# A change to a kernel

A Trainium2 kernel in Tile. Each change is traced through the code before it is run; then its result is given, and at the end why.

## The inputs

From the reference program:

~~~python
D_MODEL = 1024
BATCH = 1
SEQ = 1024
DEPTH = 1
D_PLE = 256
D_MIX = 2 * D_MODEL
D_SSM = D_MIX // 2
D_CONF = D_MIX - D_SSM
SSM_HEAD_DIM = 64
SSM_HEADS = D_SSM // SSM_HEAD_DIM
SSM_GROUPS = 2
SSM_HPG = SSM_HEADS // SSM_GROUPS
SSM_STATE = 128
SSM_CONV_K = 4
CHUNK = 128
CONF_K = 31
LN_EPS = 1e-5
RMS_EPS = 1e-5
COLS = (D_SSM,
        D_SSM,
        SSM_GROUPS * SSM_STATE,
        SSM_GROUPS * SSM_STATE,
        SSM_HEADS,
        2 * D_CONF,
        D_CONF)
D_IN_PROJ = sum(COLS)
SPLITS = tuple(int(s) for s in np.cumsum(COLS)[:-1])
DEEPNORM_ALPHA = (2.0 * DEPTH) ** 0.25
DEEPNORM_BETA = (8.0 * DEPTH) ** -0.25
kernel_name = "hybrid_ssd_conformer_deepnorm_block"
_first_inputs = setup_inputs
_narrow_inputs = setup_inputs
~~~

The reference program's inputs, by name, type and shape:

~~~text
x: float32 [1, 1024, 1024]
p: float32 [1, 1, 1024, 256]
ln_emb_g: float32 [1024]
ln_emb_b: float32 [1024]
w_in: float32 [1, 1024, 5648]
ssm_conv_w: float32 [1, 4, 1536]
ssm_conv_b: float32 [1, 1536]
dt_bias: float32 [1, 16]
a_log: float32 [1, 16]
d_skip: float32 [1, 16]
ssm_norm_g: float32 [1, 1024]
b_glu: float32 [1, 2048]
conf_conv_w: float32 [1, 31, 1024]
conf_conv_b: float32 [1, 1024]
conf_ln_g: float32 [1, 1024]
conf_ln_b: float32 [1, 1024]
w_out: float32 [1, 2048, 1024]
b_out: float32 [1, 1024]
ln1_g: float32 [1, 1024]
ln1_b: float32 [1, 1024]
w_ple_gate: float32 [1, 1024, 1024]
w_ple_proj: float32 [1, 256, 1024]
ln2_g: float32 [1, 1024]
ln2_b: float32 [1, 1024]
~~~

## The kernel

This version passes the check below. Parts that the changes do not touch are left out, as marked.

~~~python
from contextlib import ExitStack
import concourse.bass as bass
import concourse.tile as tile
from concourse import bass_utils, mybir
from concourse.masks import make_identity
from concourse._compat import with_exitstack
F32 = mybir.dt.float32
F32R = mybir.dt.float32r
AF = mybir.ActivationFunctionType
ALU = mybir.AluOpType
PSUM = bass.MemoryType.PSUM
P = 128
L = 1024
D = 1024
NK = 8
NT = 8
HEADS = 16
HD = 64
KC = 31
ALPHA = 2.0 ** 0.25
EPS = 1e-5
NEG = -1.0e30
VEC = {}
_o = 0
for _n, _w in (("lng", 8), ("lnb", 8), ("bglu", 16), ("ccw", 8 * KC), ("ccb", 8), ("clg", 8), ("clb", 8),
               ("scw", 48), ("scb", 12), ("dsk", 8), ("sng", 8)):
    VEC[_n] = _o
    _o += _w
NVEC = _o
ROWS = ["ln_emb_g", "ln_emb_b", "b_out", "ln1_g", "ln1_b", "ln2_g", "ln2_b"]
POOL_CONV = (1, 5)
# ... lines 32 to 58 stand in the diff
    wk = ctx.enter_context(tc.tile_pool(name="wk", bufs=2))
    pp = ctx.enter_context(tc.tile_pool(name="pp", bufs=1, space=PSUM))
    ple_d = [tc.dram_tile([P, D], F32, name=f"ple_d{t}") for t in range(NT)]
    ha_d = [tc.dram_tile([P, D], F32, name=f"ha_d{t}") for t in range(NT)]
    y_d = [tc.dram_tile([P, NK, P], F32, name=f"y_d{t}") for t in range(NT)]
    mix_d = tc.dram_tile([NT, P, NK, P], F32, name="mix_d")
    xbc_d = tc.dram_tile([NT, P, 12, P], F32, name="xbc_d")
    z_d = tc.dram_tile([NT, P, NK, P], F32, name="z_d")
    acs_d = tc.dram_tile([P, P], F32, name="acs_d")
    ea_d = tc.dram_tile([P, P], F32, name="ea_d")
    BUFS = {"gt": 4, "xd": 2, "u": 2, "ha": 3, "y": 2, "xb": 2, "st": 1}
    SIZE = {"u": KC - 1 + L, "xb": 12 * P}
    def work(name, tag, n=L):
        return wk.tile([P, SIZE.get(tag, L)], F32, name=name, tag=tag, bufs=BUFS[tag])[:, 0:n]
    def slabs(a, n=NK):
        return a.rearrange("p (k l) -> p k l", k=n)
    def bank(name):
        return pp.tile([P, 512], F32, name=name, tag="s", bufs=3)
    def obank(name):
        return pp.tile([P, 512], F32, name=name, tag="o", bufs=2)
    def bbank(name):
        return pp.tile([P, 512], F32, name=name, tag="b")
    def pair(name):
        return pp.tile([P, L], F32, name=name, tag="cv")
    vc = const.tile([P, NVEC], F32, name="vc")
    def v(name, i=0, n=1):
        return vc[:, VEC[name] + i:VEC[name] + i + n]
    ident = const.tile([P, P], F32, name="ident")
    make_identity(nc, ident)
    ones = const.tile([P, P], F32, name="ones")
    pool.memset(ones, 1.0)
# ... lines 90 to 95 left out
    tri = const.tile([P, P], F32, name="tri")
    pool.affine_select(out=tri, in_=ones, pattern=[[1, P]], compare_op=ALU.is_ge, fill=0.0, base=0, channel_multiplier=-1)
    fold = const.tile([P, HEADS], F32, name="fold")
    pool.tensor_tensor(out=fold, in0=ident[:, 0:HEADS], in1=ident[:, HEADS:2 * HEADS], op=ALU.add)
    pool.tensor_tensor(out=fold, in0=fold, in1=ident[:, 2 * HEADS:3 * HEADS], op=ALU.add)
    hb = const.tile([P, 16], F32, name="hb")
    dtok = const.tile([P, P], F32, name="dtok")
    nacs = const.tile([P, P], F32, name="nacs")
    dec = const.tile([P, P], F32, name="dec")
    cdec = const.tile([P, P], F32, name="cdec")
    def split(src, h, l, leng):
        act.copy(out=h.bitcast(F32R), in_=src)
        leng.tensor_tensor(out=l.bitcast(F32R), in0=src, in1=h, op=ALU.subtract)
    def three(ps, lh, ll, rh, rl, first, last):
        mm(ps, lhsT=ll, rhs=rh, start=first, stop=False)
        mm(ps, lhsT=lh, rhs=rl, start=False, stop=False)
        mm(ps, lhsT=lh, rhs=rh, start=False, stop=last)
    def small(name, n):
        return wk.tile([P, n], F32, name=name, tag=name)
    def rstd_of(var, n, tag, eng):
        ve = small("ve" + tag, n)
        eng.tensor_scalar(out=ve, in0=var, scalar1=EPS, scalar2=None, op0=ALU.add)
        rs = small("rs" + tag, n)
        pool.tensor_tensor(out=rs, in0=ve, in1=mhalf[:, 0:n], op=ALU.pow)
        return rs
    def moments(src, tag):
        st = wk.tile([P, 2, 6], F32, name="st" + tag, tag="st" + tag)
        for i in range(2):
            dve.bn_stats(out=st[:, i, :], in_=src[:, i * 512:(i + 1) * 512])
        mv = small("mv" + tag, 2)
        dve.bn_aggr(out=mv, in_=st)
        return mv[:, 0:1], rstd_of(mv[:, 1:2], 1, tag, dve)
    def area(name, tag):
        return regA.tile([P, L], F32, name=name, tag=tag, bufs={"W": 8, "E": 4, "M": 4}[tag])
    hH = [area(f"hH{k}", "W") for k in range(NK)]
    hL = [area(f"hL{k}", "E" if k < 4 else "M") for k in range(NK)]
    xts = [regB.tile([P, D], F32, name="xt", tag="B1") for t in range(NT)]
    def embed_load(t0, t1):
        for t in range(t0, t1):
            sync.dma_start(out=xts[t], in_=x[t * P:(t + 1) * P, :])
# ... lines 136 to 143 stand in the diff
        if k % 4 == 2:
# ... lines 145 to 157 stand in the diff
        dve.tensor_tensor(out=hL[k][:, hs].bitcast(F32R), in0=ps, in1=hH[k][:, hs], op=ALU.subtract)
    def weights_load(ct):
        raw, wh, wl = (regB.tile([P, NK, P], F32, name=n, tag="B2") for n in ("wraw", "wh", "wl"))
        sync.dma_start(out=raw, in_=win[ct])
        return raw, wh, wl
    def weights(ct, loaded=None):
        raw, wh, wl = loaded or weights_load(ct)
        split(raw, wh, wl, pool)
        return wh.bitcast(F32R), wl.bitcast(F32R)
    def inproj(ct, evac, halves=(0, 1), w=None):
        wh, wl = w or weights(ct)
        for half in halves:
            hs = slice(half * 512, half * 512 + 512)
            ps = bank("ps1")
            for k in range(NK):
                three(ps, wh[:, k, :], wl[:, k, :], hH[k][:, hs].bitcast(F32R), hL[k][:, hs].bitcast(F32R), k == 0, k == NK - 1)
            evac(hs, ps)
    def by_chunk(a):
        return a.rearrange("p (t l) -> p t l", l=P)
    def residual():
        ag, abb, bob = (work(n, "ha") for n in ("ag", "abb", "bob"))
        for i, tl in enumerate((ag, abb, bob)):
            sync.dma_start(out=tl, in_=rows[i:i + 1, :].broadcast_to([P, D]))
        for a in (ag, abb):
            tc.keep_in_program_order(pool.tensor_scalar(out=a, in0=a, scalar1=ALPHA, scalar2=0.0, op0=ALU.mult, op1=ALU.add))
        pool.tensor_tensor(out=abb, in0=abb, in1=bob, op=ALU.add)
        for t in range(NT):
            pool.tensor_tensor(out=xts[t], in0=xts[t], in1=ag, op=ALU.mult)
# ... lines 186 to 291 stand in the diff
        ga = work("ga", "gt")
        tb = work("tb", "gt")
        def eva(hs, ps):
            act.activation(out=ga[:, hs], in_=ps, func=AF.Identity, scale=0.5, bias=hb[:, j:j + 1])
        def evb(hs, ps):
            act.activation(out=tb[:, hs], in_=ps, func=AF.Tanh, scale=0.5, bias=hb[:, 8 + j:9 + j])
        if j == 0:
            opening(eva, evb)
        else:
            inproj(T_GA + j, eva)
            inproj(T_GB + j, evb)
        u = work("u", "u", KC - 1 + L)
        pad = pool.memset(u[:, 0:KC - 1], 0.0)
        if j == 0:
            tc.keep_in_program_order(pad)
        dve.scalar_tensor_tensor(out=u[:, KC - 1:], in0=tb, scalar=1.0, in1=ga, op0=ALU.add, op1=ALU.mult)
        acc = regB.tile([P, L], F32, name="acc", tag="B1")
        if j in POOL_CONV:
            act.activation(out=acc, in_=u[:, 0:L], func=AF.Identity, scale=v("ccw", j * KC), bias=v("ccb", j))
            for i in range(1, KC):
                pr = work("prod", "xd")
                act.activation(out=pr, in_=u[:, i:i + L], func=AF.Copy, scale=v("ccw", j * KC + i))
                pool.tensor_tensor(out=acc, in0=acc, in1=pr, op=ALU.add)
        else:
            pc = pair("pc")
            first_tap(FT31, pc, u[:, 0:L], v("ccw", j * KC), v("ccb", j))
            for i in range(1, KC):
                dve.scalar_tensor_tensor(out=pc if i + 1 < KC else acc, in0=u[:, i:i + L], scalar=v("ccw", j * KC + i), in1=pc, op0=ALU.mult, op1=ALU.add)
        accs.append(acc)
    def gate_tile(j, tag):
        cg = work("cg", tag)
        inproj(T_CG + j, lambda hs, ps: act.activation(out=cg[:, hs], in_=ps, func=AF.Silu))
        act.activation(out=accs[j], in_=accs[j], func=AF.Silu, scale=v("clg", j), bias=v("clb", j))
        dve.tensor_tensor(out=accs[j], in0=accs[j], in1=cg, op=ALU.mult)
        sync.dma_start(out=mix_d[:, :, j, :].rearrange("t p l -> p t l"), in_=by_chunk(accs[j]))
    def dt_weights():
        t2 = wk.tile([P, 2 * P], F32, name="dt2", tag="cbm", bufs=1)
        raw = slabs(t2[:, 0:P])
        wh2 = slabs(wk.tile([P, 2 * P], F32, name="wh2", tag="btok"))
        sync.dma_start(out=raw, in_=wdt)
        hd = t2[:, P:P + 2 * HEADS].rearrange("p (a h) -> p a h", a=2)
        sync.dma_start(out=hd, in_=heads.unsqueeze(0).broadcast_to([P, 2, HEADS]))
        act.copy(out=wh2[:, :, 0:HEADS].bitcast(F32R), in_=raw)
        dve.tensor_tensor(out=wh2[:, :, HEADS:].bitcast(F32R), in0=raw, in1=wh2[:, :, 0:HEADS], op=ALU.subtract)
        return t2, hd, wh2
# ... lines 337 to 343 stand in the diff
            pl = bank("psl")
            for k in range(NK):
                mm(ps[0:2 * HEADS], lhsT=wh2[:, k, :].bitcast(F32R), rhs=hH[k][:, hs].bitcast(F32R), start=k == 0, stop=k == NK - 1)
                mm(pl[0:HEADS], lhsT=wh2[:, k, 0:HEADS].bitcast(F32R), rhs=hL[k][:, hs].bitcast(F32R), start=k == 0, stop=k == NK - 1)
            act.copy(out=dtr[0:2 * HEADS, hs], in_=ps[0:2 * HEADS])
            dve.tensor_copy(out=dtr[2 * HEADS:3 * HEADS, hs], in_=pl[0:HEADS])
        pst = obank("pstd")
        for t in range(NT):
            th = slice(t * HEADS, (t + 1) * HEADS)
            tk = slice(t * P, (t + 1) * P)
            mm(pst[:, th], lhsT=dtr[0:3 * HEADS, tk], rhs=fold[0:3 * HEADS], start=True, stop=True)
        vv, e, s, s2, q = (t1[:, i * P:(i + 1) * P] for i in range(5))
        def b3(a):
            return a.rearrange("p (t h) -> p t h", h=HEADS)
        def bh(a):
            return a.unsqueeze(1).broadcast_to([P, NT, HEADS])
        dve.tensor_tensor(out=b3(vv), in0=b3(pst[:, 0:P]), in1=bh(hd[:, 0, :]), op=ALU.add)
        dve.scalar_tensor_tensor(out=e, in0=vv, scalar=-1.0, in1=vv, op0=ALU.mult, op1=ALU.min)
        act.activation(out=e, in_=e, func=AF.Exp)
        dve.tensor_scalar(out=s, in0=e, scalar1=2.0, scalar2=None, op0=ALU.add)
        dve.reciprocal(out=s, in_=s)
        dve.tensor_tensor(out=s, in0=s, in1=e, op=ALU.mult)
        dve.tensor_tensor(out=s2, in0=s, in1=s, op=ALU.mult)
        dve.tensor_scalar(out=q, in0=s2, scalar1=1.0 / 17, scalar2=None, op0=ALU.mult)
        for n in (15, 13, 11, 9, 7, 5, 3):
            dve.scalar_tensor_tensor(out=q, in0=q, scalar=1.0 / n, in1=s2, op0=ALU.add, op1=ALU.mult)
        dve.scalar_tensor_tensor(out=q, in0=q, scalar=1.0, in1=s, op0=ALU.add, op1=ALU.mult)
        dve.tensor_scalar(out=q, in0=q, scalar1=2.0, scalar2=None, op0=ALU.mult)
        dve.scalar_tensor_tensor(out=dtok, in0=vv, scalar=0.0, in1=q, op0=ALU.max, op1=ALU.add)
        an = t2[:, P + 2 * HEADS:P + 3 * HEADS]
        act.activation(out=an, in_=hd[:, 1, :], func=AF.Exp)
        dve.scalar_tensor_tensor(out=b3(dec), in0=b3(dtok), scalar=-1.0, in1=bh(an), op0=ALU.mult, op1=ALU.mult)
    def decays():
        ar, er = (wk.tile([P, P], F32, name=n, tag="dg") for n in ("ar", "er"))
        psa = obank("psa")
        mm(psa[:, 0:P], lhsT=tri, rhs=dec, start=True, stop=True)
        mm(psa[:, P:2 * P], lhsT=ones, rhs=dec, start=True, stop=True)
        dve.tensor_scalar(out=nacs, in0=psa[:, 0:P], scalar1=-1.0, scalar2=None, op0=ALU.mult)
        dve.tensor_tensor(out=dec, in0=psa[:, P:2 * P], in1=nacs, op=ALU.add)
# ... lines 383 to 389 stand in the diff
        sync.dma_start(out=ea_d, in_=er)
    def xbc_tile(ct, i):
        xin = work("xin", "xb", 3 + L)
        pool.memset(xin[:, 0:3], 0.0)
        inproj(ct, lambda hs, ps: act.copy(out=xin[:, 3 + hs.start:3 + hs.stop], in_=ps))
        acc = work("cacc", "ha")
        for half in range(2):
            o = half * 512
            pc = obank("pc4")
            first_tap(FT4, pc, xin[:, o:o + 512], v("scw", i * 4), v("scb", i))
            for j in range(1, 4):
                dve.scalar_tensor_tensor(out=pc, in0=xin[:, o + j:o + j + 512], scalar=v("scw", i * 4 + j), in1=pc, op0=ALU.mult, op1=ALU.add)
            act.activation(out=acc[:, o:o + 512], in_=pc, func=AF.Silu)
        sync.dma_start(out=xbc_d[:, :, i, :].rearrange("t p l -> p t l"), in_=by_chunk(acc))
    def z_tile(j):
        zt = work("zt", "y")
        inproj(T_Z + j, lambda hs, ps: act.activation(out=zt[:, hs], in_=ps, func=AF.Silu))
        sync.dma_start(out=z_d[:, :, j, :].rearrange("t p l -> p t l"), in_=by_chunk(zt))
    def conf_norm():
        for half in range(2):
            hs = slice(half * 512, half * 512 + 512)
            mu = obank("mu")
            mm(mu, lhsT=invd, rhs=cs[:, hs], start=True, stop=True)
            for k in range(NK):
                dve.tensor_tensor(out=accs[k][:, hs], in0=accs[k][:, hs], in1=mu, op=ALU.subtract)
        qs = work("qs", "gt")
        act.activation(out=qs, in_=accs[0], func=AF.Square)
        for k in range(1, NK):
            sq = work("sq", "gt")
            act.activation(out=sq, in_=accs[k], func=AF.Square)
            pool.tensor_tensor(out=qs, in0=qs, in1=sq, op=ALU.add)
        pv = obank("pv")
        for t in range(NT):
            mm(pv[:, t:t + 1], lhsT=qs[:, t * P:(t + 1) * P], rhs=invd[:, 0:1], start=True, stop=True)
        rs = rstd_of(pv[:, 0:NT], NT, "c", dve)
        for half in range(2):
            hs = slice(half * 512, half * 512 + 512)
            rb = obank("rb")
            for i in range(4):
                dg = small("dg", P)
                dve.tensor_scalar(out=dg, in0=ident, scalar1=rs[:, half * 4 + i:half * 4 + i + 1], scalar2=None, op0=ALU.mult)
                mm(rb[:, i * P:(i + 1) * P], lhsT=ones, rhs=dg, start=True, stop=True)
            for k in range(NK):
                dve.tensor_tensor(out=accs[k][:, hs], in0=accs[k][:, hs], in1=rb, op=ALU.mult)
# ... lines 434 to 455 stand in the diff
        for g in range(2):
            gt = slabs(work("gt", "gt"))
# ... lines 458 to 536 stand in the diff
        rsm = const.tile([P, 2], F32, name=f"rsm{c}")
        vem = small("vem", 2)
        dve.tensor_scalar(out=vem, in0=pr[:, 0:2], scalar1=EPS, scalar2=None, op0=ALU.add)
# ... lines 540 to 550 stand in the diff
        for n in range(2):
            nn = slice(n * 512, n * 512 + 512)
# ... lines 553 to 568 stand in the diff
        sync.dma_start(out=r, in_=ha_d[c])
        for g in range(2):
            for n in range(2):
                nn = slice(n * 512, n * 512 + 512)
                ps = obank("pss")
                for k in range(4):
                    j = g * 4 + k
# ... lines 576 to 588 stand in the diff
        pl = work("pl3", "st")
        sync.dma_start(out=pl, in_=ple_d[c])
        gt = work("gt3", "xb", D)
        st = wk.tile([P, 3, 6], F32, name="st2", tag="st2")
        parts = (512, 512) if c < NT - 1 else (512, 256, 256)
        for i, w in enumerate(parts):
            nn = slice(sum(parts[:i]), sum(parts[:i]) + w)
            ps = bank("psg")[:, 0:w]
            for k in range(NK):
                ks = slice(k * P, (k + 1) * P)
                three(ps, hTH[:, ks].bitcast(F32R), hTL[:, ks].bitcast(F32R), wg[k][0][:, nn], wg[k][1][:, nn], k == 0, k == NK - 1)
            act.activation(out=gt[:, nn], in_=ps, func=AF.Sigmoid)
            dve.tensor_tensor(out=gt[:, nn], in0=gt[:, nn], in1=pl[:, nn], op=ALU.mult)
            dve.scalar_tensor_tensor(out=gt[:, nn], in0=r[:, nn], scalar=ALPHA, in1=gt[:, nn], op0=ALU.mult, op1=ALU.add)
# ... lines 603 to 625 stand in the diff
            residual()
        if j == 1:
            pool.tensor_tensor(out=cs, in0=accs[0], in1=accs[1], op=ALU.add)
        elif j > 1:
            pool.tensor_tensor(out=cs, in0=cs, in1=accs[j], op=ALU.add)
# ... lines 631 to 637 stand in the diff
        gate_tile(j, CG_TAGS[j])
# ... lines 639 to 675 stand in the diff
            ahead.append(turned(c, rs[0]))
            rs.append(out_proj(c + 2, *ys.pop(0)))
            if c + 4 < NT:
                ys.append(y_load(c + 4))
        if c + 3 >= NT and c + 1 < NT:
            ahead.append(turned(c + 1, rs[1]))
        gate(c, rs.pop(0), *ahead.pop(0))
def _columns(np, inputs):
    def per(a, n):
        return a.reshape(n, P).T
    cols = {
        "lng": per(inputs["ln_emb_g"], 8), "lnb": per(inputs["ln_emb_b"], 8), "bglu": per(inputs["b_glu"][0], 16),
        "ccw": inputs["conf_conv_w"][0].reshape(KC, 8, P).transpose(2, 1, 0).reshape(P, 8 * KC),
        "ccb": per(inputs["conf_conv_b"][0], 8), "clg": per(inputs["conf_ln_g"][0], 8), "clb": per(inputs["conf_ln_b"][0], 8),
        "scw": inputs["ssm_conv_w"][0].reshape(4, 12, P).transpose(2, 1, 0).reshape(P, 48),
        "scb": per(inputs["ssm_conv_b"][0], 12), "dsk": per(np.repeat(inputs["d_skip"][0], HD), 8),
        "sng": per(inputs["ssm_norm_g"][0], 8),
    }
    return np.ascontiguousarray(np.concatenate([cols[n] for n in VEC], axis=1))
def kernel(**inputs):
# ... lines 696 to 702 left out
    host = {
        "x": inputs["x"][0],
        "pT": inputs["p"][0, 0].T.reshape(2, P, L).transpose(1, 0, 2),
# ... lines 706 to 716 left out
    for name, a in host.items():
        a = np.ascontiguousarray(a)
        arrays[f"in_{name}_dram"] = a
        args.append(nc.dram_tensor(f"in_{name}_dram", a.shape, mybir.dt.from_np(a.dtype), kind="ExternalInput").ap())
    args.append(nc.dram_tensor("out_0_dram", (L, D), F32, kind="ExternalOutput").ap())
# ... lines 722 to 725 left out
~~~

## The check

Each version is built for the chip and then run in the instruction-level simulator with its race detector on. The run must end, and the outputs must be finite and agree with the reference within bounds. A version can fail by a data race, a semaphore race, a deadlock, NaN or inf, wrong values, a read of memory that it has not written, or a refusal by the build. The simulator fills memory that was never written with NaN and refuses most reads of bytes that still belong to an earlier tile. Tile gives a tile its slot at its first write; tiles of one tag take their slots in the order in which the code first writes them, while other ready work may be reordered; a deadlock over slots is found when the kernel is built.

## Change 1, to the kernel above

~~~diff
--- before.py
+++ after.py
@@ -32,27 +32,29 @@
 N_DEC = 4
 FT31, FT4 = 0, 1
 LAST_Z = 2
-CG_TAGS = ["y", "y", "ha", "ha", "ha", "xd", "y", "y"]
+CG_TAGS = ["y", "y", "ha", "ha", "ha", "st", "y", "y"]
 T_XS, T_Z, T_B, T_C, T_GA, T_GB, T_CG = 0, 8, 16, 18, 20, 28, 36
 @with_exitstack
 def tile_block(ctx: ExitStack, tc: tile.TileContext, x, pT, wple, win, wdt, wout, wgate, vec, rows, heads, out):
     nc = tc.nc
-    pinned = []
+    pinned, woven = [], []
     class Ordered:
-        def __init__(self, engine):
-            self.engine = engine
+        def __init__(self, engine, *lists):
+            self.engine, self.lists = engine, lists
         def __getattr__(self, name):
             method = getattr(self.engine, name)
             def call(*args, **kw):
                 ins = method(*args, **kw)
-                if pinned:
+                if any(self.lists):
                     tc.keep_in_program_order(ins)
                 return ins
             return call
-    pe, act, dve, pool = Ordered(nc.tensor), Ordered(nc.scalar), Ordered(nc.vector), Ordered(nc.gpsimd)
-    sync = Ordered(nc.sync)
+    pe = Ordered(nc.tensor, pinned, woven)
+    act, dve, pool, sync = (Ordered(e, woven) for e in (nc.scalar, nc.vector, nc.gpsimd, nc.sync))
     def mm(*args, **kw):
         pe.matmul(*args, **kw)
+    def transpose(**kw):
+        pe.transpose(**kw)
     const = ctx.enter_context(tc.tile_pool(name="const", bufs=1))
     regA = ctx.enter_context(tc.tile_pool(name="regA", bufs=4))
     regB = ctx.enter_context(tc.tile_pool(name="regB", bufs=8))
@@ -136,8 +138,13 @@
     stats = {}
     def embed_stats(t):
         stats[t] = moments(xts[t], "0")
-    def embed_norm(t):
+    def embed_norm(t, scalar):
         mu, rs = stats.pop(t)
+        if scalar:
+            nm = small("nm0", 1)
+            pool.tensor_scalar(out=nm, in0=mu, scalar1=rs, scalar2=-1.0, op0=ALU.mult, op1=ALU.mult)
+            act.activation(out=xts[t], in_=xts[t], func=AF.Identity, scale=rs, bias=nm)
+            return
         dve.tensor_scalar(out=xts[t], in0=xts[t], scalar1=mu, scalar2=rs, op0=ALU.subtract, op1=ALU.mult)
     turns = {}
     def embed_turn(half, k):
@@ -145,13 +152,13 @@
             turns[half] = pair("pst2")
         ps = obank("pst") if k % 4 < 2 else turns[half][:, k % 2 * 512:k % 2 * 512 + 512]
         for i in range(4):
-            pe.transpose(out=ps[:, i * P:(i + 1) * P], in_=xts[half * 4 + i][:, k * P:(k + 1) * P], identity=ident)
+            transpose(out=ps[:, i * P:(i + 1) * P], in_=xts[half * 4 + i][:, k * P:(k + 1) * P], identity=ident)
         turns[half, k] = ps
-    def embed_split(half, k):
+    def embed_split(half, k, scalar):
         ps = turns.pop((half, k))
         hs = slice(half * 512, half * 512 + 512)
         act.activation(out=ps, in_=ps, func=AF.Identity, scale=v("lng", k), bias=v("lnb", k))
-        if k % 2 or half == 0:
+        if scalar:
             act.copy(out=hH[k][:, hs].bitcast(F32R), in_=ps)
         else:
             dve.tensor_copy(out=hH[k][:, hs].bitcast(F32R), in_=ps)
@@ -186,106 +193,122 @@
             pool.tensor_tensor(out=xts[t], in0=xts[t], in1=abb, op=ALU.add)
             sync.dma_start(out=ha_d[t], in_=xts[t])
     parts = {}
-    def ple_load():
-        tags = iter(["u", "u", "xd", "xd", "gt", "gt", "ha", "ha"])
-        for src, nm in ((wple, "wp"), (pT, "pp")):
-            for k in range(2):
-                raw = work(nm + "raw", "xb") if nm == "wp" else regB.tile([P, L], F32, name=nm + "raw", tag="B2")
-                parts[nm, k] = (raw, work(nm + "H", next(tags)), work(nm + "L", next(tags)))
-        first = [(nm, k, 0) for k in range(2) for nm in ("wp", "pp")]
-        for nm, k, half in first + [(nm, k, 1) for nm in ("wp", "pp") for k in range(2)]:
-            hs = slice(half * 512, half * 512 + 512)
-            sync.dma_start(out=parts[nm, k][0][:, hs], in_={"wp": wple, "pp": pT}[nm][:, k, hs])
-            split(*(a[:, hs] for a in parts[nm, k]), dve)
+    def ple_load(nm, half):
+        hs = slice(half * 512, half * 512 + 512)
+        raw = slabs(work("wpraw", "xb", L) if nm == "wp" else regB.tile([P, L], F32, name="ppraw", tag="B2"), 2)
+        tags = {("wp", 0): "u", ("pp", 0): "xd", ("wp", 1): "gt", ("pp", 1): "ha"}
+        h, l = (slabs(work(nm + i, tags[nm, half], L), 2) for i in "HL")
+        sync.dma_start(out=raw, in_={"wp": wple, "pp": pT}[nm][:, :, hs])
+        parts[nm, half] = raw, h, l
+    def ple_split(nm, half, leng):
+        for k in range(2):
+            split(*(a[:, k, :] for a in parts[nm, half]), leng)
     pls = {}
-    def ple_step(i):
-        t, n = i // 2, i % 2
+    def ple_step(t, n, ps):
         if n == 0:
             pls[t] = work("pl", "xb" if t % 4 > 1 else "y", L)
-        pl = pls[t]
-        tk = slice(t * P, (t + 1) * P)
         nn = slice(n * 512, n * 512 + 512)
-        ps = bank("psp")
+        tk = slice(t % 4 * P, t % 4 * P + P)
         for k in range(2):
-            w, p = ([a.bitcast(F32R) for a in parts[nm, k][1:]] for nm in ("wp", "pp"))
-            three(ps, p[0][:, tk], p[1][:, tk], w[0][:, nn], w[1][:, nn], k == 0, k == 1)
-        act.copy(out=pl[:, nn], in_=ps)
-        if n:
-            sync.dma_start(out=ple_d[t], in_=pl)
+            w, p = ([a[:, k, :].bitcast(F32R) for a in i[1:]] for i in (parts["wp", n], parts["pp", t // 4]))
+            three(ps, p[0][:, tk], p[1][:, tk], w[0], w[1], k == 0, k == 1)
+            if (t, n, k) == (0, 0, 0):
+                dummies(4)
+        act.copy(out=pls[t][:, nn], in_=ps)
+    def ple_store(t):
+        sync.dma_start(out=ple_d[t], in_=pls[t])
+    warm = bbank("warm")
+    def dummies(n):
+        for _ in range(n):
+            mm(warm[:, 0:P], lhsT=ones, rhs=ones, start=True, stop=True)
     def first_tap(scalar, o, src, w, b):
         if scalar:
             act.activation(out=o, in_=src, func=AF.Identity, scale=w, bias=b)
         else:
             dve.tensor_scalar(out=o, in0=src, scalar1=w, scalar2=b, op0=ALU.mult, op1=ALU.add)
     def opening(eva, evb):
+        woven.append(True)
+        dummies(12)
+        for nm, half in (("wp", 0), ("pp", 0), ("wp", 1)):
+            ple_load(nm, half)
+        embed_load(0, 2)
+        sync.dma_start(out=vc, in_=vec)
+        embed_load(2, 4)
         lo = weights_load(T_GA), weights_load(T_GB)
-        for i in range(4):
-            ple_step(i)
+        ple_load("pp", 1)
+        for nm, half in (("wp", 0), ("pp", 0), ("wp", 1)):
+            ple_split(nm, half, dve)
+        ple_step(0, 0, bank("psp"))
+        ple_step(1, 0, bank("psp"))
         embed_stats(0)
-        embed_load(4, 6)
-        ple_step(4)
-        ple_step(5)
+        ple_step(2, 0, bank("psp"))
         embed_stats(1)
-        embed_norm(0)
-        embed_load(6, 8)
-        for t in (1, 2):
-            ple_step(2 * t + 4)
-            ple_step(2 * t + 5)
-            embed_stats(t + 1)
-            embed_norm(t)
-        ple_step(10)
-        ple_step(11)
-        embed_norm(3)
-        w = [weights(None, i) for i in lo]
+        embed_norm(0, True)
+        ple_step(3, 0, bank("psp"))
+        embed_stats(2)
+        embed_norm(1, True)
+        ple_step(0, 1, bank("psp"))
+        ple_store(0)
+        embed_stats(3)
+        ple_step(1, 1, bank("psp"))
+        ple_store(1)
+        embed_norm(2, False)
+        embed_load(4, 8)
+        w = [weights(None, lo[0])]
+        ple_step(2, 1, bank("psp"))
+        ple_store(2)
+        embed_norm(3, False)
         dve.tensor_scalar(out=hb, in0=v("bglu", 0, 16), scalar1=0.5, scalar2=None, op0=ALU.mult)
+        ple_step(3, 1, bank("psp"))
+        ple_store(3)
+        w.append(weights(None, lo[1]))
         for k in range(4):
             embed_turn(0, k)
-        ple_step(12)
-        embed_split(0, 0)
-        embed_stats(4)
-        ple_step(13)
-        embed_split(0, 1)
-        embed_stats(5)
-        embed_norm(4)
-        embed_turn(0, 4)
-        embed_split(0, 2)
-        embed_stats(6)
-        embed_norm(5)
-        ple_step(14)
-        embed_split(0, 3)
-        embed_turn(0, 5)
-        embed_stats(7)
-        embed_norm(6)
-        ple_step(15)
-        embed_turn(0, 6)
-        embed_turn(0, 7)
-        embed_split(0, 4)
-        embed_norm(7)
-        for k in range(5, 8):
-            embed_split(0, k)
         banks = [bank("ps1") for _ in w]
         def both(half, k):
             hs = slice(half * 512, half * 512 + 512)
             for ps, (wh, wl) in zip(banks, w):
                 three(ps, wh[:, k, :], wl[:, k, :], hH[k][:, hs].bitcast(F32R), hL[k][:, hs].bitcast(F32R), k == 0, k == NK - 1)
         for k in range(NK):
+            embed_split(0, k, k not in (1, 2))
+            if k == 3:
+                ple_split("pp", 1, pool)
             both(0, k)
-            if k > 4:
-                embed_turn(1, k - 5)
-        embed_turn(1, 3)
-        embed_split(1, 0)
+            for i in {0: (4,), 1: (5,), 3: (6, 7)}.get(k, ()):
+                embed_turn(0, i)
+            if k in (4, 5):
+                embed_stats(k)
+        embed_stats(6)
+        embed_norm(4, True)
+        embed_stats(7)
+        embed_norm(5, True)
+        embed_norm(6, False)
+        embed_norm(7, False)
         eva(slice(0, 512), banks[0])
         evb(slice(0, 512), banks[1])
+        ple_step(4, 0, bank("psp"))
+        ple_step(4, 1, bbank("psp"))
+        ple_store(4)
+        for k in range(4):
+            embed_turn(1, k)
+        ple_step(5, 0, bank("psp"))
         banks = [bank("ps1") for _ in w]
         for k in range(NK):
-            if k:
-                embed_split(1, k)
+            embed_split(1, k, k % 2 > 0)
             both(1, k)
             for i in {0: (4,), 1: (5,), 3: (6, 7)}.get(k, ()):
                 embed_turn(1, i)
+            if k == 1:
+                ple_step(5, 1, bbank("psp"))
+                ple_store(5)
         eva(slice(512, 1024), banks[0])
         evb(slice(512, 1024), banks[1])
-        pinned.clear()
+        for t in (6, 7):
+            ple_step(t, 0, bank("psp"))
+            ple_step(t, 1, bbank("psp"))
+            ple_store(t)
+        dtw.append(dt_weights())
+        woven.clear()
     accs = []
     cs = work("cs", "st")
     def conf_tile(j):
@@ -337,7 +360,7 @@
     def dt_path():
         t1 = work("dt1", "ha")
         dtr = work("dtr", "xb", L)
-        t2, hd, wh2 = dtw
+        t2, hd, wh2 = dtw[0]
         for half in range(2):
             hs = slice(half * 512, half * 512 + 512)
             ps = bank("psd")
@@ -383,7 +406,7 @@
         act.activation(out=dec, in_=dec, func=AF.Exp)
         act.activation(out=cdec, in_=psa[:, P:2 * P], func=AF.Exp)
         psr = obank("psr")
-        pe.transpose(out=psr[:, 0:P], in_=nacs, identity=ident)
+        transpose(out=psr[:, 0:P], in_=nacs, identity=ident)
         dve.tensor_scalar(out=ar, in0=psr[:, 0:P], scalar1=-1.0, scalar2=None, op0=ALU.mult)
         sync.dma_start(out=acs_d, in_=ar)
         act.activation(out=er, in_=ar, func=AF.Exp)
@@ -434,22 +457,21 @@
     def bslot(name, tag):
         return regB.tile([P, D], F32, name=name, tag=tag)
     def out_weight(src, get, tag, last, scale=None, leng=pool):
-        raw = work("wor", last) if last else get("wor", tag)
+        raw = area("wor", last) if last == "W" else work("wor", last) if last else get("wor", tag)
         sync.dma_start(out=raw, in_=src)
         h, l = get("woh", tag), get("wol", tag)
         if scale is None:
             split(raw, h, l, leng)
         else:
             act.activation(out=h.bitcast(F32R), in_=raw, func=AF.Copy, scale=scale)
-            dve.scalar_tensor_tensor(out=l.bitcast(F32R), in0=raw, scalar=scale, in1=h, op0=ALU.mult, op1=ALU.subtract)
+            tc.keep_in_program_order(dve.scalar_tensor_tensor(out=l.bitcast(F32R), in0=raw, scalar=scale, in1=h, op0=ALU.mult, op1=ALU.subtract))
         return h.bitcast(F32R), l.bitcast(F32R)
-    state = work("state", "st")
     rss = []
     def col(a, c, h, n=1):
         return a[:, c * HEADS + h:c * HEADS + h + n]
     def heads3(a):
         return a.rearrange("p (h d) -> p h d", d=HD)
-    def prep(c):
+    def prep_load(c):
         xb = slabs(work("xb", "xb", 12 * P), 12)
         sync.dma_start(out=xb, in_=xbc_d[c])
         gg = []
@@ -458,79 +480,86 @@
             r0 = c * HEADS + g * 8
             sync.dma_start(out=gt, in_=acs_d[r0:r0 + 8, :].unsqueeze(0).broadcast_to([P, 8, P]))
             gg.append(gt)
+        for h in range(HEADS):
+            sl = gg[h // 8][:, h % 8, :]
+            act.activation(out=sl, in_=sl, func=AF.Exp, bias=col(nacs, c, h))
+        return xb, gg
+    def state_decay(c):
         ea = slabs(work("ea", "u") if c == 0 else area("ea", "E"))
         for q in range(2):
             er = ea_d[c * HEADS:(c + 1) * HEADS, :].rearrange("(t q) l -> q t l", q=2)[q]
             sync.dma_start(out=ea[q * HD:(q + 1) * HD], in_=er.unsqueeze(0).broadcast_to([HD, NK, P]))
-        for h in range(HEADS):
-            sl = gg[h // 8][:, h % 8, :]
-            act.activation(out=sl, in_=sl, func=AF.Exp, bias=col(nacs, c, h))
+        return ea
+    def prep(c, xb, gg):
+        def late(ins):
+            if c < 2:
+                tc.keep_in_program_order(ins)
         xdt = work("xdt", "xd")
         xt = pair("xtok")
         for t in range(NK):
-            pe.transpose(out=xt[:, t * P:(t + 1) * P], in_=xb[:, t, :], identity=ident)
-        dve.tensor_tensor(out=heads3(xdt), in0=heads3(xt), in1=col(dtok, c, 0, HEADS).unsqueeze(2).broadcast_to([P, HEADS, HD]), op=ALU.mult)
-        xdd = work("xdd", "u") if c == 0 else area("xdd", "E")
-        for h in range(HEADS):
+            transpose(out=xt[:, t * P:(t + 1) * P], in_=xb[:, t, :], identity=ident)
+        late(dve.tensor_tensor(out=heads3(xdt), in0=heads3(xt), in1=col(dtok, c, 0, HEADS).unsqueeze(2).broadcast_to([P, HEADS, HD]), op=ALU.mult))
+        xdd = (work("xdd", "u") if c == 0 else area("xdd", "E")) if c + 1 < NT else None
+        for h in range(HEADS if c + 1 < NT else 0):
             act.activation(out=xdd[:, h * HD:(h + 1) * HD], in_=xdt[:, h * HD:(h + 1) * HD], func=AF.Copy, scale=col(dec, c, h))
         bps = bbank("bps")
         for g in range(2):
-            pe.transpose(out=bps[:, g * P:(g + 1) * P], in_=xb[:, 8 + g, :], identity=ident)
+            transpose(out=bps[:, g * P:(g + 1) * P], in_=xb[:, 8 + g, :], identity=ident)
             mm(bps[:, (2 + g) * P:(3 + g) * P], lhsT=xb[:, 8 + g, :], rhs=xb[:, 10 + g, :], start=True, stop=True)
         btok = wk.tile([P, 2 * P], F32, name="btok", tag="btok")
         act.copy(out=btok, in_=bps[:, 0:2 * P])
         cbm = wk.tile([P, 2, P], F32, name="cbm", tag="cbm", bufs=1)
-        dve.tensor_tensor(out=cbm, in0=bps[:, 2 * P:4 * P].rearrange("p (g l) -> p g l", g=2),
-                                in1=tri.unsqueeze(1).broadcast_to([P, 2, P]), op=ALU.mult)
+        late(dve.tensor_tensor(out=cbm, in0=bps[:, 2 * P:4 * P].rearrange("p (g l) -> p g l", g=2),
+                                     in1=tri.unsqueeze(1).broadcast_to([P, 2, P]), op=ALU.mult))
         for g in range(2):
-            dve.scalar_tensor_tensor(out=gg[g], in0=gg[g], scalar=1.0, in1=cbm[:, g:g + 1, :].broadcast_to([P, 8, P]), op0=ALU.min, op1=ALU.mult)
-        return xb, gg, ea, xdt, xdd, btok
+            late(dve.scalar_tensor_tensor(out=gg[g], in0=gg[g], scalar=1.0, in1=cbm[:, g:g + 1, :].broadcast_to([P, 8, P]), op0=ALU.min, op1=ALU.mult))
+        return xb, gg, xdt, xdd, btok
     def z_load(c):
-        sz = slabs(work("sz", "xd" if c == 0 else "u"))
+        sz = slabs(work("sz", "u") if c else area("sz", "W"))
         sync.dma_start(out=sz, in_=z_d[c])
         return sz
-    def chunk(c, sz, xb, gg, ea, xdt, xdd, btok):
-        y = slabs(work("y", "y"))
+    def from_state(c, xb, ea):
         for g in range(2):
-            ys = y[:, g * 4:g * 4 + 4, :]
             es = ea[:, g * 4:g * 4 + 4, :]
-            if c:
-                yo = bank("yo")
-                for t in range(4):
-                    j = g * 4 + t
-                    mm(yo[:, t * P:(t + 1) * P], lhsT=state[:, j * P:(j + 1) * P], rhs=xb[:, 10 + g, :], start=True, stop=True)
-                dve.tensor_tensor(out=es, in0=slabs(yo, 4), in1=es, op=ALU.mult)
-            yd = bank("yd")
-            for h in range(8):
-                q = h % 2
-                t = h // 2
-                hh = g * 8 + h
-                mm(yd[q * HD:(q + 1) * HD, t * P:(t + 1) * P], lhsT=xdt[:, hh * HD:(hh + 1) * HD], rhs=gg[g][:, h, :], start=True, stop=True)
+            yo = bank("yo")
             for t in range(4):
                 j = g * 4 + t
-                dve.scalar_tensor_tensor(out=y[:, j, :], in0=xb[:, j, :], scalar=v("dsk", j), in1=yd[:, t * P:(t + 1) * P], op0=ALU.mult, op1=ALU.add)
+                mm(yo[:, t * P:(t + 1) * P], lhsT=state[:, j * P:(j + 1) * P], rhs=xb[:, 10 + g, :], start=True, stop=True)
+            dve.tensor_tensor(out=es, in0=slabs(yo, 4), in1=es, op=ALU.mult)
+        if c + 1 < NT:
+            pool.tensor_tensor(out=heads3(state), in0=heads3(state),
+                                    in1=col(cdec, c, 0, HEADS).unsqueeze(2).broadcast_to([P, HEADS, HD]), op=ALU.mult)
+    def inside(c, g, y, xb, gg, ea, xdt):
+        yd = bank("yd")
+        for h in range(8):
+            q = h % 2
+            t = h // 2
+            hh = g * 8 + h
+            mm(yd[q * HD:(q + 1) * HD, t * P:(t + 1) * P], lhsT=xdt[:, hh * HD:(hh + 1) * HD], rhs=gg[g][:, h, :], start=True, stop=True)
+        for t in range(4):
+            j = g * 4 + t
+            dve.scalar_tensor_tensor(out=y[:, j, :], in0=xb[:, j, :], scalar=v("dsk", j), in1=yd[:, t * P:(t + 1) * P], op0=ALU.mult, op1=ALU.add)
+        if c:
+            ys = y[:, g * 4:g * 4 + 4, :]
+            pool.tensor_tensor(out=ys, in0=ys, in1=ea[:, g * 4:g * 4 + 4, :], op=ALU.add)
+    def advance(c, xdd, btok):
+        for g in range(2):
+            sp = bank("sp")
+            gs = slice(g * 512, g * 512 + 512)
+            mm(sp, lhsT=btok[:, g * P:(g + 1) * P], rhs=xdd[:, gs], start=True, stop=True)
             if c:
-                pool.tensor_tensor(out=ys, in0=ys, in1=es, op=ALU.add)
+                dve.tensor_tensor(out=state[:, gs], in0=state[:, gs], in1=sp, op=ALU.add)
+            else:
+                dve.tensor_copy(out=state[:, gs], in_=sp)
+    def gated(c, y, ea, sz):
         pool.tensor_tensor(out=y, in0=y, in1=sz, op=ALU.mult)
         sync.dma_start(out=y_d[c], in_=y)
-        if c + 1 < NT:
-            if c:
-                pool.tensor_tensor(out=heads3(state), in0=heads3(state),
-                                        in1=col(cdec, c, 0, HEADS).unsqueeze(2).broadcast_to([P, HEADS, HD]), op=ALU.mult)
-            for g in range(2):
-                sp = bank("sp")
-                gs = slice(g * 512, g * 512 + 512)
-                mm(sp, lhsT=btok[:, g * P:(g + 1) * P], rhs=xdd[:, gs], start=True, stop=True)
-                if c:
-                    dve.tensor_tensor(out=state[:, gs], in0=state[:, gs], in1=sp, op=ALU.add)
-                else:
-                    dve.tensor_copy(out=state[:, gs], in_=sp)
-        return y, ea
-    def mean_square(c, y, ea):
         sq = ea.rearrange("p (g t) l -> p g t l", g=2)
         act.activation(out=sq, in_=y.rearrange("p (g t) l -> p g t l", g=2), func=AF.Square)
         pool.tensor_tensor(out=sq[:, :, 0:2, :], in0=sq[:, :, 0:2, :], in1=sq[:, :, 2:4, :], op=ALU.add)
         pool.tensor_tensor(out=sq[:, :, 0, :], in0=sq[:, :, 0, :], in1=sq[:, :, 1, :], op=ALU.add)
+        return sq
+    def mean_square(c, sq):
         pr = bbank("pr")
         for g in range(2):
             mm(pr[:, g:g + 1], lhsT=sq[:, g, 0, :], rhs=inv512[:, 0:1], start=True, stop=True)
@@ -540,11 +569,11 @@
         pool.tensor_tensor(out=rsm, in0=vem, in1=mhalf[:, 0:2], op=ALU.pow)
         rss.append(rsm)
     def mix_load(c):
-        raw = slabs(work("mraw", "xb", L) if c == 0 else area("mraw", "M"))
+        raw = slabs(work("mraw", "st") if c == 0 else area("mraw", "W"))
         sync.dma_start(out=raw, in_=mix_d[c])
         ha = work("ha", "ha")
         sync.dma_start(out=ha, in_=ha_d[c])
-        mH, mL = slabs(area("mH", "M")), slabs(area("mL", "M"))
+        mH, mL = (slabs(area(n, "M") if 0 < c < NT - 1 else work(n, "gt" if c else "ha")) for n in ("mH", "mL"))
         split(raw, mH, mL, pool if c else dve)
         return mH.bitcast(F32R), mL.bitcast(F32R), ha
     def conf_out(c, mH, mL, ha):
@@ -553,16 +582,20 @@
             ps = obank("pso")
             for k in range(NK):
                 three(ps, mH[:, k, :], mL[:, k, :], wc[k][0][:, nn], wc[k][1][:, nn], k == 0, k == NK - 1)
-            dve.tensor_tensor(out=ha[:, nn], in0=ha[:, nn], in1=ps, op=ALU.add)
-        sync.dma_start(out=ha_d[c], in_=ha)
+                if k == NK - 1:
+                    dve.tensor_tensor(out=ha[:, nn], in0=ha[:, nn], in1=ps, op=ALU.add)
+                    if n:
+                        sync.dma_start(out=ha_d[c], in_=ha)
+                yield
     def y_load(c):
         raw = slabs(work("yraw", "y"))
         sync.dma_start(out=raw, in_=y_d[c])
         yH = slabs(work("yH", "xd"))
         split(raw, yH, raw, dve if c < 2 else pool)
         return yH.bitcast(F32R), raw.bitcast(F32R)
-    def affine(o, src, mu, rs, g, b):
+    def centred(o, src, mu, g):
         dve.scalar_tensor_tensor(out=o, in0=src, scalar=mu, in1=g, op0=ALU.subtract, op1=ALU.mult)
+    def scaled(o, rs, b):
         dve.scalar_tensor_tensor(out=o, in0=o, scalar=rs, in1=b, op0=ALU.mult, op1=ALU.add)
     def out_proj(c, yH, yL):
         r = work("r", "ha")
@@ -576,13 +609,14 @@
                     three(ps, yH[:, j, :], yL[:, j, :], ws[j][0][:, nn], ws[j][1][:, nn], k == 0, k == 3)
                 dve.scalar_tensor_tensor(out=r[:, nn], in0=ps, scalar=rss[c][:, g:g + 1], in1=r[:, nn], op0=ALU.mult, op1=ALU.add)
         mu, rs = moments(r, "1")
-        affine(r, r, mu, rs, gb[0], gb[1])
+        centred(r, r, mu, gb[0])
+        scaled(r, rs, gb[1])
         return r
     def turned(c, r):
         hTH, hTL = (work(n, tag, L) for n, tag in (("hTH", "u" if c + 2 < NT else "xd"), ("hTL", "u" if c + 2 < NT else "y")))
         pt = pair("pt")
         for k in range(NK):
-            pe.transpose(out=pt[:, k * P:(k + 1) * P], in_=r[:, k * P:(k + 1) * P], identity=ident)
+            transpose(out=pt[:, k * P:(k + 1) * P], in_=r[:, k * P:(k + 1) * P], identity=ident)
         split(pt, hTH, hTL, dve)
         return hTH, hTL
     def gate(c, r, hTH, hTL):
@@ -603,23 +637,17 @@
             dve.bn_stats(out=st[:, i, :], in_=gt[:, nn])
         mv = small("mv2", 2)
         dve.bn_aggr(out=mv, in_=st[:, 0:len(parts), :])
-        rs = rstd_of(mv[:, 1:2], 1, "2", pool)
-        step = D if c < NT - 1 else 512
-        for o in range(0, D, step):
-            nn = slice(o, o + step)
-            affine(gt[:, nn], gt[:, nn], mv[:, 0:1], rs, gb[2][:, nn], gb[3][:, nn])
+        rs = rstd_of(mv[:, 1:2], 1, "2", pool if c < NT - 1 else dve)
+        halves = [slice(0, D)] if c < NT - 1 else [slice(0, 512), slice(512, D)]
+        for nn in halves:
+            centred(gt[:, nn], gt[:, nn], mv[:, 0:1], gb[2][:, nn])
+        for nn in halves:
+            scaled(gt[:, nn], rs, gb[3][:, nn])
             sync.dma_start(out=out[c * P:(c + 1) * P, nn], in_=gt[:, nn])
     others = [dt_path] + [lambda i=i: xbc_tile(T_B + i, 8 + i) for i in range(4)]
     others.insert(N_DEC, decays)
     others += [lambda i=i: xbc_tile(T_XS + i, i) for i in range(8)] + [lambda j=j: z_tile(j) for j in range(NK)]
-    pinned.append(True)
-    warm = bbank("warm")
-    for _ in range(10):
-        mm(warm[:, 0:P], lhsT=ones, rhs=ones, start=True, stop=True)
-    ple_load()
-    dtw = dt_weights()
-    embed_load(0, 4)
-    sync.dma_start(out=vc, in_=vec)
+    dtw = []
     for j in range(NK):
         conf_tile(j)
         if j == 0:
@@ -631,7 +659,8 @@
         for _ in range(2):
             others.pop(0)()
     conf_norm()
-    ready = [prep(0)]
+    ready = [prep(0, *prep_load(0)), prep(1, *prep_load(1))]
+    eas = [state_decay(0)]
     while len(others) > LAST_Z:
         others.pop(0)()
     for j in range(NK):
@@ -639,37 +668,68 @@
     for f in others:
         f()
     regs = [(bslot, "B1")] * 4 + [(bslot, "B2")] * 4
-    wc = [out_weight(wout[NK + k], *regs[k], "y" if k % 4 == 3 else None) for k in range(NK)]
-    mix = [mix_load(0)]
+    conf = [conf_out(0, *mix_load(0))]
+    wc = [out_weight(wout[NK + k], *regs[k], {3: "y", 7: "W"}.get(k)) for k in range(NK)]
+    def turn(n):
+        for _ in range(n):
+            if next(conf[0], conf) is conf:
+                conf.pop(0)
+                next(conf[0])
+    state = work("state", "st")
     szs = [z_load(0)]
-    ready.append(prep(1))
+    eas.append(state_decay(1))
     szs.append(z_load(1))
     ws = []
+    sq = None
     for c in range(NT):
-        done = chunk(c, szs.pop(0), *ready.pop(0))
+        xb, gg, xdt, xdd, btok = ready.pop(0)
+        ea = eas.pop(0)
+        y = slabs(work("y", "y"))
+        pinned.append(True)
+        if c:
+            from_state(c, xb, ea)
+            if c + 1 < NT:
+                ready.append(prep(c + 1, *loaded))
+            turn(5)
+        for g in range(2):
+            inside(c, g, y, xb, gg, ea, xdt)
+        turn(3 if c else 2)
+        if c + 1 < NT:
+            conf.append(conf_out(c + 1, *mix_load(c + 1)))
+        if c:
+            turn(2)
+        if c + 1 < NT:
+            advance(c, xdd, btok)
+        if c:
+            mean_square(c - 1, sq)
         if c + 2 < NT:
-            ready.append(prep(c + 2))
+            loaded = prep_load(c + 2)
+            eas.append(state_decay(c + 2))
+        sq = gated(c, y, ea, szs.pop(0))
+        if c + 2 < NT:
             szs.append(z_load(c + 2))
-        mean_square(c, *done)
-        if c + 1 < NT:
-            mix.append(mix_load(c + 1))
-        conf_out(c, *mix.pop(0))
         if c < 3:
             ws.append(out_weight(wout[c], area, "W", None, v("sng", c)))
+        turn(6)
+    turn(6)
+    mean_square(NT - 1, sq)
+    turn(2)
+    pinned.clear()
     ys = []
     for k in range(3, NK):
         if k in (4, 6):
             ys.append(y_load(len(ys)))
-        ws.append(out_weight(wout[k], area, "W" if k < 4 else "E" if k < 6 else "M", "xb" if k in (3, 5, 7) else None, v("sng", k)))
+        ws.append(out_weight(wout[k], area, "W" if k < 4 else "E" if k < 6 else "M", {4: None, 5: "u", 7: "u"}.get(k, "xb"), v("sng", k)))
     gb = []
     for i in range(4):
         r = work(f"gb{i}", "gt")
         sync.dma_start(out=r, in_=rows[3 + i:4 + i, :].broadcast_to([P, D]))
         gb.append(r)
-    wg = [out_weight(wgate[k], *regs[k], "xb" if k % 4 == 3 else None, leng=dve if k % 2 else pool) for k in range(NK)]
     rs, ahead = [], []
     for c in range(2):
         rs.append(out_proj(c, *ys.pop(0)))
+        if c == 0:
+            wg = [out_weight(wgate[k], *regs[k], "xb" if k % 4 == 3 else None, leng=dve if k % 2 else pool) for k in range(NK)]
         ys.append(y_load(c + 2))
     for c in range(NT):
         if c + 2 < NT:
~~~

### Trace

1. The diff, hunk by hunk.
- Header: `CG_TAGS[5]` goes from "xd" to "st"; a list `woven` joins `pinned`; `act, dve, pool, sync` become `Ordered(e, woven)` and `pe` is ordered by either list; `transpose` wraps `pe.transpose`.
- Embedding: `embed_norm(t, scalar)` gains a GpSimd and ScalarE path with the tile "nm0"; `embed_split` takes `scalar`.
- PLE and opening: `ple_load`, `ple_split`, `ple_step` and `ple_store` work on half slabs in tags "xb", "B2", "u", "xd", "gt", "ha"; `opening` is rewritten under `woven`, with `dt_weights()` at its end.
- `dt_path`: reads `dtw[0]`.
- SSM part: `prep` is split into `prep_load`, `state_decay`, `prep`; `chunk` becomes `from_state`, `inside`, `advance`, `gated`; `conf_out` becomes a generator; `mix_load`, `z_load` and `state` change tags or place.
- Tail: `affine` becomes `centred` and `scaled`; loop order, out weights and the driver change.

2. Header. While `woven` is non-empty, `if any(self.lists): tc.keep_in_program_order(ins)` pins every instruction of PE, ScalarE, VectorE, GpSimd and sync. Inside `opening` each engine therefore issues in the written order. The condition for progress is that no slot wait depends on an access that stands later in an engine's order behind the waiter's own chain. Every tag used in the opening needs that test.

3. PLE data. `raw = slabs(..., 2)` is [P, 2, 512] and the source `[:, :, hs]` is the same shape. For t = 5, n = 1, `parts["pp", 1]` with tk = 128..256 gives tokens 640..768, and `parts["wp", 1]` gives columns 512..1024. That agrees with `nn`. The split of ("pp", 1) stands at k == 3, before `ple_step(4, 0, ...)`. Every half has a writer before its first read.

4. Larger slots in the opening. B2 has 8: ppraw 0, two wraw, ppraw 1, then wh, wl twice, which is exactly 8. "u" holds the wp 0 pair, "xd" the pp 0 pair, "gt" the wp 1 pair plus ga and tb (4 of 4), "ha" the pp 1 pair (2 of 3). "xb" holds two wpraw, both split before `ple_step(2, 0, ...)` writes pl(2). "y" holds pl(0) and pl(1), stored before pl(4). These are closed by the order of `ple_split` and `ple_store`.

5. PSUM in the opening. Tags are "s" 3, "o" 2, "b" 1 and "cv" 1 of two banks, eight in all. `embed_turn(0, 4)` takes an "o" bank after `embed_split(0, 0)`; turns 6 and 7 take "cv" after splits 2 and 3. `warm` gets its last write in `dummies(4)`, before the first `bbank("psp")`. The dummies sit inside the accumulation group of `ps`, but in another bank; the Trainium skill says `first_mm` clears bits only over its own bank and quadrants. No conflict follows.

6. Small tiles. `moments(src, "0")` creates `st0`, `mv0`, `ve0` and `rs0`. `small` is `wk.tile([P, n], F32, name=name, tag=name)` with no `bufs`, so the pool's `bufs=2` applies: two slots for mv0 and two for rs0. Each pair (mu, rs) lives until its `embed_norm`. How many are open at once?
First half: stats 0, stats 1 (two open), norm 0, stats 2, norm 1, stats 3, norm 2, norm 3. Never above two. At stats 2 the release of mv0(0) needs GpSimd `nm` of norm 0, written earlier; its rs0 needs the ScalarE activation, also earlier. This half is sound.

7. Second half. In the loop, `if k in (4, 5): embed_stats(k)` opens 4 and 5, with no norm after them inside the loop. Then follow
`embed_stats(6)`
`embed_norm(4, True)`
`embed_stats(7)`
`embed_norm(5, True)`.
At `embed_stats(6)` mv0(4) and mv0(5) are both still to be read. Three are open against two slots. In the removed code `embed_norm(4)` stood before `embed_stats(6)`, so only two were open there.

8. Can mv0(4) be freed before mv0(6) is written? Its last reader is in `embed_norm(4, True)`: `pool.tensor_scalar(out=nm, in0=mu, scalar1=rs, ...)`, on GpSimd. In GpSimd's written order that instruction stands after the `pool.tensor_tensor(out=rs, in0=ve, in1=mhalf..., op=ALU.pow)` of stats 6, and both are pinned, since `woven.clear()` comes only at the end of `opening`. The chain is:
- VectorE `bn_aggr(out=mv, ...)` of 6 waits for a slot of mv0, so for nm of norm 4;
- nm of norm 4 stands behind the pow of 6 on GpSimd;
- the pow of 6 reads `ve0(6)`, which VectorE writes from mv0(6);
- that needs the `bn_aggr` of 6.
This closes a cycle.

9. Is there another exit? mv0(5) is no help: its reader is in norm 5, later still. Slots of 2 and 3 were the ones that 4 and 5 took. The rs0 tag repeats the pattern: the pow of 6 needs rs0(4) free, whose readers are nm and the ScalarE activation of norm 4, both behind it. A reorder of nm ahead of the pow would break the cycle, but `keep_in_program_order` exists to forbid exactly that on one engine. Its body is not printed; its name and this use as the weaving order leave little other reading.

10. Remaining places, briefly. `cs`, cg of tile 5, mraw(0) and `state` pass through the one "st" slot in that order, each last read before the next is needed. Turns: chunk 0 gives 2 + 6 = 8, chunks 1 to 7 give 5 + 3 + 2 + 6 = 16 each, the end 6 + 2, so 8 + 112 + 8 = 128 = 8 × 16 yields. `mix_load(1)` needs a "ha" slot from mH(0), mL(0) or ha(0); conf_out(0) ends in chunk 1's first eight turns, before conf_out(1) starts. `prep(1)` takes `area("xdd", "E")` while hL is still read by later tiles; outside `woven` and `pinned` those tiles may go first, and the `late` VectorE instructions do not read xdd. None of this is met before the opening.

11. Weighing. One fault stands: three open `mv0` tiles against two slots under pinned GpSimd and VectorE order, in the second half of the opening. It depends on no timing, and a slot deadlock is found at build. No race or wrong value is reached earlier. The forecast is that the build reports a deadlock.

Verdict before the run: it deadlocks (chance of passing: 5 in 100).

### Result

The version deadlocked.

~~~text
DeadlockException: Deadlock detected!
Tile abb_726 (needed by I-729, InstDMACopy from kernel.py::47) is waiting for a slot of tag 'ha' of pool 'wk' (bufs=3); all of that tag's slots are held by ag_725, ppH_191, ppL_192.
Tile wor_4184 (needed by I-4185, InstDMACopy from kernel.py::47) is waiting for a slot of tag 'W' of pool 'regA' (bufs=8); all of that tag's slots are held by hH0_125, hH1_126, hH2_127, hH3_128, hH4_129, hH5_130, hH6_131, hH7_132.
Tile wl_907 (needed by I-910, InstTensorTensor from kernel.py::47) is waiting for a slot of tag 'B2' of pool 'regB' (bufs=8); all of that tag's slots are held by wh_183, wh_187, wh_832, wh_906, wl_184, wl_188, wl_833, wraw_905.
Tile mv0_472 (needed by I-473, InstBNStatsAggregate from kernel.py::47) is waiting for a slot of tag 'mv0' (without tag= or offset=, a tile's tag is its name) of pool 'wk' (bufs=2); all of that tag's slots are held by mv0_427, mv0_445.
If the tiles on a line above must be live at the same time, raise bufs= for their tag or give some of them another tag.
  line 782, in kernel: with _tile.TileContext(nc, schedule_with_timeline_sim=True) as tc:
~~~

## Trying a fix

Steps 7 and 8 found it: in the message's last line, `mv0_472` is the tile of `embed_stats(6)`, and `mv0_427` and `mv0_445` are those of token tiles 4 and 5. A repair must place each norm's reads before the statistics that reuse its slot.

~~~diff
--- before.py
+++ after.py
@@ -279,8 +279,8 @@
             if k in (4, 5):
                 embed_stats(k)
+        embed_norm(4, True)
         embed_stats(6)
-        embed_norm(4, True)
+        embed_norm(5, True)
         embed_stats(7)
-        embed_norm(5, True)
         embed_norm(6, False)
         embed_norm(7, False)
~~~

Norm 4 now releases `mv0` and `rs0` before statistics 6 need them, and norm 5 does the same for 7, so at most two pairs are open. No tile or byte is added. The waits on `ha`, `B2` and `W` name tiles whose readers stand in or behind the blocked opening and should clear with it. The remaining risk is a fault that the deadlock hid in the rewritten chunk loop or the tail, where only PE is pinned. Chance of passing: 77 in 100.

The patched version passed the check.

The patched version passed, so the cycle is gone and no second fault showed in the chunk loop or the tail; it was not run on a chip. The patch cures the fault, giving up only the place of `embed_stats(6)` ahead of norm 4 and that of `embed_stats(7)` ahead of norm 5. The `mv0` wait is the last of the four slot waits, not the message's last line. "A repair must place" is too strong: a third slot for both `mv0` and `rs0` would also break the cycle with no line moved, though that was not run. "Only PE is pinned" is false: in the chunk loop and the tail `out_weight` keeps a VectorE instruction in order where it is given a `scale`, and `pinned.clear()` precedes the tail.

## Why change 1 failed

Tile's slot rule decides it: a tile of a tag that is full waits for the last readers of an earlier tile, so where `woven` fixes each engine's order, those readers have to stand, on their own engines, ahead of any work that needs the waiting tile. The two slots come from `bufs=2` of `wk`, since `small` gives no count. Before the change, `embed_norm(4)` stood before `embed_stats(6)`, and the opening was pinned too: every engine was an `Ordered` that tested `pinned`. What closed the cycle is therefore the new order of the calls, not the pinning.

On a chip. The build stops while the instructions are being ordered, so no program exists and nothing reaches a chip.

The trace in hindsight. The verdict was right. Steps 6, 7 and 8 decided it and hold: the slot count, the three open tiles and the VectorE to GpSimd cycle. Step 9 rests on `keep_in_program_order`, whose body is not printed; the deadlock bears out its reading and settles the doubt about another exit for `mv0`. Step 9 also saw the same pattern in `rs0`; the message does not list that tag, and the order in the patched version frees it along with `mv0`. The patched version leaves the lines of steps 3 and 4 and the recount of step 10 (8 + 112 + 8 = 128) as they were, and it passed.

To carry over. Where engines are pinned to program order and a change moves the first write of a tile ahead of the last reads of earlier tiles of its tag, count the tiles of that tag open at once against `bufs`, and follow the last reader on its own engine to see whether it stands behind work that needs the waiting tile.
